# A change to a kernel

A Trainium2 kernel in Tile for eight cores. Each change is traced through the code before it is run; then its result is given, and at the end why.

## The inputs

From the reference program:

~~~python
D_MODEL = 1024
BATCH = 1
SEQ = 1024
DEPTH = 1
CHUNK = 64
Q_BLOCK = 128
PLE_DIM = 256
DEEPNORM_ALPHA = (2 * DEPTH) ** 0.25
DEEPNORM_BETA = (8 * DEPTH) ** -0.25
LN_EPS = 1e-5
RMS_EPS = 1e-6
MIX_WIDTH = D_MODEL
HEAD_DIM = 64
POOL_WIDTH = MIX_WIDTH // 4
POOL_GROUPS = 4
POOL_GROUP_DIM = POOL_WIDTH // POOL_GROUPS
POOL_WINDOWS = (2, 4, 8, 16)
SSD_WIDTH = 3 * MIX_WIDTH // 8
SSD_HEADS = SSD_WIDTH // HEAD_DIM
SSD_GROUPS = 2
SSD_STATE = 128
SSD_CONV = 4
SSD_XBC_WIDTH = SSD_WIDTH + 2 * SSD_GROUPS * SSD_STATE
SB_WIDTH = MIX_WIDTH - POOL_WIDTH - SSD_WIDTH
SB_HEADS = SB_WIDTH // HEAD_DIM
COL_POOL = 0
COL_Z = COL_POOL + POOL_WIDTH
COL_XBC = COL_Z + SSD_WIDTH
COL_DT = COL_XBC + SSD_XBC_WIDTH
COL_Q = COL_DT + SSD_HEADS
COL_K = COL_Q + SB_WIDTH
COL_V = COL_K + SB_WIDTH
IN_COLS = COL_V + SB_WIDTH
D_FF = ((8 * D_MODEL // 3 + 255) // 256) * 256
FFN_CONV = 3
kernel_name = 'hybrid_pool_ssd_stickbreak_deepnorm_trunk'
~~~

The reference program's inputs, by name, type and shape, before any split over the cores:

~~~text
x: bfloat16 [1, 1024, 1024]
p: bfloat16 [1, 1, 1024, 256]
w_in: bfloat16 [1, 1024, 2694]
pool_w: bfloat16 [1, 4, 64, 64]
pool_scale: bfloat16 [1, 256]
ssd_conv_w: bfloat16 [1, 4, 896]
ssd_conv_b: bfloat16 [1, 896]
ssd_dt_bias: bfloat16 [1, 6]
ssd_a_log: bfloat16 [1, 6]
ssd_d: bfloat16 [1, 6]
ssd_norm_w: bfloat16 [1, 384]
w_out: bfloat16 [1, 1024, 1024]
ln1_g: bfloat16 [1, 1024]
ln1_b: bfloat16 [1, 1024]
ffn_w_up: bfloat16 [1, 1024, 5632]
ffn_conv_w: bfloat16 [1, 3, 5632]
ffn_conv_b: bfloat16 [1, 5632]
ffn_w_down: bfloat16 [1, 2816, 1024]
ln2_g: bfloat16 [1, 1024]
ln2_b: bfloat16 [1, 1024]
ple_w_gate: bfloat16 [1, 1024, 1024]
ple_w_proj: bfloat16 [1, 256, 1024]
~~~

## The kernel

This version passes the check below. Parts that the changes do not touch are left out, as marked.

~~~python
from contextlib import ExitStack
import concourse.bass as bass
import concourse.tile as tile
from concourse import mybir
BF = mybir.dt.bfloat16
F32 = mybir.dt.float32
ACT = mybir.ActivationFunctionType
OP = mybir.AluOpType
GROUPS = [list(range(8))]
ALPHA = 2.0 ** 0.25
NEG = -1.0e30
DEP = mybir.DependencyInfo(mybir.DependencyClass.Sync, mybir.DependencyReason.DATA)
_DUMP = ()
def input_shard_spec():
    return {}
def kernel(tc, ins, outs):
    nc = tc.nc
    es = ExitStack()
    ds = bass.ds
    pid_s = nc.sync.partition_id()
    pid_v = nc.vector.partition_id()
    pid_a = nc.scalar.partition_id()
    cst = es.enter_context(tc.sbuf_pool(name="cst", bufs=1))
    wts = es.enter_context(tc.sbuf_pool(name="wts", bufs=1))
    dmp = [0]
    def dump(name, ap, parts=128):
        if name not in _DUMP:
            return
        n = 1
        for d in ap.shape[1:]:
            n *= d
        t = cst.tile([128, 1024], BF, name="dump")
        nc.vector.memset(t[:], 0.0)
        dst = t[0:parts, 0:n]
        names = "abcd"[: len(ap.shape) - 1]
        if len(names) > 1:
            kw = {c: ap.shape[i + 1] for i, c in enumerate(names)}
            dst = dst.rearrange("p (%s) -> p %s" % (" ".join(names), " ".join(names)), **kw)
        nc.vector.tensor_copy(dst, ap)
        nc.sync.dma_start(out=outs[0][0, dmp[0] * 128:(dmp[0] + 1) * 128, :], in_=t[:])
        dmp[0] += 1
    def exchange(out_ap, in_ap, repeat=None, rearrange=None, stream=None):
        with tc.collective(replica_groups=GROUPS, shared_outs=[out_ap], sems=1, stream=stream) as cc:
            inc = cc.remote_dma_broadcast_einops(
                out_ap, in_ap, remote_sem=cc.sems[0], repeat=repeat, rearrange=rearrange)
            cc.wait_inc(cc.sems[0], inc, acquire=[out_ap])
    def after(inst, *earlier):
        for e in earlier:
            tc.add_manual_dep(inst.ins, e.ins.name, DEP, reason="load order")
    pre = []
    def load(out, in_, *gates, depth=3):
        d = nc.sync.dma_start(out=out, in_=in_)
        after(d, *gates)
        if len(pre) >= depth:
            after(d, pre[-depth])
        pre.append(d)
        return d
    x = ins["x"][0]
    win = ins["w_in"][0].rearrange("(k p) c -> p k c", p=128)
    xkv = cst.tile([128, 1024], BF, name="xkv")
    xtok = cst.tile([128, 1024], BF, name="xtok")
    xhal = cst.tile([32, 1024], BF, name="xhal")
    ms = ExitStack()
    ET = mybir.EngineType
    ms.enter_context(tc.manual_schedule(engines={ET.PE, ET.Activation, ET.DVE, ET.Pool, ET.SP}))
    mx = ExitStack()
    mxp = mx.enter_context(tc.sbuf_pool(name="mxp", bufs=1))
    wi = ExitStack()
    wip = wi.enter_context(tc.sbuf_pool(name="wip", bufs=1, side="right"))
    wxa = wip.tile([128, 8, 512], BF, name="wxa")
    wxb = wip.tile([128, 8, 384], BF, name="wxb")
    wdt = wip.tile([128, 8, 6], BF, name="wdt")
    wk = wip.tile([128, 8, 384], BF, name="wk")
    wv = wip.tile([128, 8, 384], BF, name="wv")
    wq = wip.tile([128, 8, 384], BF, name="wq")
    wp = wip.tile([128, 8, 256], BF, name="wp")
    dg = wip.tile([128, 28, 128], BF, name="dg", tag="dgz")
    prmc = cst.tile([28, 128], BF, name="prmc")
    prm = cst.tile([21, 128], BF, name="prm")
    cbr = cst.tile([1, 896], BF, name="cbr")
    hp = cst.tile([128, 3, 6], BF, name="hp")
    pwb = cst.tile([128, 2, 128], BF, name="pwb")
    rows = lambda h: h[:].flatten().rearrange("(t p) -> t p", p=128)
    mhalf = cst.tile([128, 2], F32, name="mhalf")
    nc.vector.memset(mhalf[:], -0.5)
    warm = cst.tile([128, 2], F32, name="warm")
# ... lines 87 to 91 left out
    nc.scalar.dma_start(out=cbr[:], in_=ins["ssd_conv_b"][0:1, :])
    nc.sync.dma_start(out=wxa[:, 0:4, :], in_=win[:, 0:4, 640:1152])
    nc.sync.dma_start(out=xtok[0:64, :], in_=x[ds(pid_s * 64, 64), :])
    nc.sync.dma_start(out=xtok[64:128, :], in_=x[ds(pid_s * 64 + 512, 64), :])
    nc.sync.dma_start(out=xhal[0:16, :], in_=x[ds((pid_s * 64 + 1008) % 1024, 16), :])
    nc.sync.dma_start(out=xhal[16:32, :], in_=x[ds(pid_s * 64 + 496, 16), :])
    nc.sync.dma_start(out=wxa[:, 4:8, :], in_=win[:, 4:8, 640:1152])
    nc.sync.dma_start(out=wxb[:], in_=win[:, :, 1152:1536])
    nc.sync.dma_start(out=xkv[:], in_=x[ds(pid_s * 128, 128), :])
    nc.sync.dma_start(out=wk[:], in_=win[:, :, 1926:2310])
    nc.sync.dma_start(out=wv[:], in_=win[:, :, 2310:2694])
    nc.sync.dma_start(out=wq[:], in_=win[:, :, 1542:1926])
    nc.sync.dma_start(out=hp[:, 2, :], in_=ins["ssd_d"][0].partition_broadcast(128))
    nc.sync.dma_start(out=prm[0:2, :], in_=rows(ins["pool_scale"]))
    nc.sync.dma_start(out=prm[2:5, :], in_=rows(ins["ssd_norm_w"]))
    nc.sync.dma_start(out=prm[5:13, :], in_=rows(ins["ln1_g"]))
    nc.sync.dma_start(out=prm[13:21, :], in_=rows(ins["ln1_b"]))
    wrm = mxp.tile([128, 512], BF, name="wrm")
    nc.vector.memset(wrm[:], 0.0)
    ident = cst.tile([128, 128], BF, name="ident")
    nc.gpsimd.memset(ident[:], 1.0)
    nc.gpsimd.affine_select(out=ident[:], in_=ident[:], compare_op=OP.is_equal, fill=0.0,
                            base=0, pattern=[[-1, 128]], channel_multiplier=1)
    nones = cst.tile([128, 128], BF, name="nones")
    nc.vector.memset(nones[:], -1.0)
    ones = cst.tile([128, 128], F32, name="ones")
    nc.vector.memset(ones[:], 1.0)
    ahi = 1.1875
    al = cst.tile([128, 2, 128], BF, name="al")
    for i, v in enumerate((ahi, ALPHA - ahi)):
        nc.gpsimd.tensor_scalar(al[:, i, :], ident[:], v, None, OP.mult)
    hrow = cst.tile([1, 128], BF, name="hrow")
    nc.vector.memset(hrow[:], 0.5)
    blk = cst.tile([128, 2], F32, name="blk")
    nc.vector.memset(blk[:], 0.0)
    nc.vector.memset(blk[0:64, 0:1], 1.0)
    nc.vector.memset(blk[64:128, 1:2], 1.0)
    nzt = cst.tile([128, 8], F32, name="nzt")
    nc.vector.memset(nzt[:], 1.0)
    nc.vector.memset(nzt[:, 0:1], 0.0)
    nz = cst.tile([128, 1], F32, name="nz")
    nc.vector.tensor_copy(nz[:], nzt[:, ds(pid_v, 1)])
    iz = cst.tile([128, 1], F32, name="iz")
    nc.vector.tensor_scalar(iz[:], nz[:], -1.0, 1.0, OP.mult, OP.add)
    qz = mxp.tile([128, 3, 2, 128], BF, name="qz")
    nc.vector.memset(qz[0:64, :, 1, :], 0.0)
    nc.vector.memset(qz[64:128, :, 0, :], 0.0)
    hsend = mxp.tile([128, 8, 2, 48], BF, name="hsend")
    nc.vector.memset(hsend[:, 0, 0, :], 0.0)
    acc3 = mxp.tile([128, 768], BF, name="acc3")
    accv = acc3[:].rearrange("p (h c) -> p h c", c=128)
    nc.vector.memset(accv[:, :, 0:64], 0.0)
    m1 = cst.tile([128, 128], F32, name="m1")
    nc.gpsimd.affine_select(out=m1[:], in_=ones[:], compare_op=OP.is_gt, fill=0.0,
                            base=0, pattern=[[-1, 128]], channel_multiplier=1)
    nc.gpsimd.memset(m1[64:128, 0:64], 0.0)
    m2 = cst.tile([128, 128], F32, name="m2")
    nc.gpsimd.affine_select(out=m2[:], in_=ones[:], compare_op=OP.is_ge, fill=0.0,
                            base=0, pattern=[[1, 128]], channel_multiplier=-1)
    nc.gpsimd.memset(m2[0:64, 64:128], 0.0)
    ngm = cst.tile([128, 128], BF, name="ngm")
    nc.gpsimd.memset(ngm[:], 0.0)
    nc.gpsimd.affine_select(out=ngm[:], in_=ngm[:], compare_op=OP.is_ge, fill=NEG,
                            base=0, pattern=[[1, 128]], channel_multiplier=-1)
    nc.gpsimd.memset(ngm[0:64, 64:128], NEG)
    wtab = cst.tile([128, 896], BF, name="wtab")
    nc.gpsimd.memset(wtab[:], 0.0)
    nc.gpsimd.affine_select(out=wtab[:], in_=wtab[:], compare_op=OP.is_gt, fill=NEG,
                            base=-384, pattern=[[1, 896]], channel_multiplier=-1)
    ntri = cst.tile([128, 128], BF, name="ntri")
# ... lines 162 to 164 left out
    cnt = cst.tile([128, 2, 64], F32, name="cnt")
# ... lines 166 to 172 left out
    psu = pm.enter_context(tc.psum_pool(name="psu", bufs=2))
    psm = pm.enter_context(tc.psum_pool(name="psm", bufs=3))
    pso = pm.enter_context(tc.psum_pool(name="pso", bufs=1))
    def pt(shape, dt=F32, name="m"):
        return psm.tile(shape, dt, name=name, tag="m")
    def spin(n):
        w = psu.tile([128, 512], F32, name="spin", tag="u")
        for i in range(n):
            nc.tensor.matmul(w[:], lhsT=wrm[:, 0:128], rhs=wrm[:], start=True, stop=True)
# ... lines 182 to 185 left out
    pcc = cst.tile([128, 28], F32, name="pcc")
    nc.vector.tensor_copy(pcc[:], pcv[:])
    dg = wip.tile([128, 28, 128], BF, name="dg", tag="dgz")
# ... lines 189 to 195 left out
    xT = mxp.tile([128, 8, 2, 80], BF, name="xT")
# ... lines 197 to 202 left out
    xTm = mxp.tile([128, 8, 128], BF, name="xTm")
# ... lines 204 to 213 left out
    dtr = mxp.tile([128, 6], F32, name="dtr")
    nc.vector.tensor_add(dtr[:], pdt[:], hp[:, 0, :])
    dt = mxp.tile([128, 6], F32, name="dt")
    nc.scalar.activation(dt[:], dtr[:], ACT.Softplus)
    ea_log = mxp.tile([128, 6], F32, name="ea_log")
# ... lines 219 to 222 left out
    adt = mxp.tile([128, 6], F32, name="adt")
    nc.vector.scalar_tensor_tensor(adt[:], dt[:], -1.0, ea_log[:], OP.mult, OP.mult)
    adt2 = mxp.tile([128, 2, 6], F32, name="adt2")
    for b in range(2):
        nc.vector.tensor_scalar(adt2[:, b, :], adt[:], blk[:, b:b + 1], None, OP.mult)
    adtM = mxp.tile([128, 6, 128], F32, name="adtM", tag="adtM")
    nc.gpsimd.tensor_tensor(adtM[:], m2[:].unsqueeze(1).to_broadcast([128, 6, 128]),
                            adt[:].unsqueeze(2).to_broadcast([128, 6, 128]), OP.mult)
    inv = cst.tile([128, 2, 2, 64], F32, name="inv")
    for t in range(2):
        for hf in range(2):
            w = float((2, 4, 8, 16)[2 * t + hf])
            s = slice(64 * hf, 64 * hf + 64)
            nc.vector.tensor_scalar_min(cnt[s, t, :], cnt[s, t, :], w)
            nc.vector.memset(inv[s, t, :, :], 1.0 / w)
    icnt = cst.tile([128, 2, 64], F32, name="icnt")
    nc.vector.reciprocal(icnt[:], cnt[:])
    nc.vector.tensor_sub(icnt[:], icnt[:], inv[:, :, 0, :])
    nc.vector.scalar_tensor_tensor(inv[:, :, 0, :], icnt[:], iz[:], inv[:, :, 0, :], OP.mult, OP.add)
    u = mxp.tile([128, 7, 2, 67], BF, name="u")
    for t0, eng in ((0, nc.scalar.copy), (3, nc.vector.tensor_copy), (6, nc.scalar.copy)):
        nt = min(3, 7 - t0)
        pxb = pt([128, 3, 2, 67])
        for i in range(nt):
            t = t0 + i
            wx = wxa[:, :, t * 128:(t + 1) * 128] if t < 4 else wxb[:, :, t * 128 - 512:t * 128 - 384]
            for k in range(8):
                nc.tensor.matmul(pxb[:, i, :, :], lhsT=wx[:, k, :], rhs=xT[:, k, :, 13:80],
                                 start=k == 0, stop=k == 7)
        eng(u[:, t0:t0 + nt, :, :], pxb[:, 0:nt, :, :])
    xkT = mxp.tile([128, 8, 128], BF, name="xkT")
    pxk = [psu.tile([128, 4, 128], BF, name="pxk", tag="u") for i in range(2)]
    for k in range(8):
        nc.tensor.transpose(pxk[k // 4][:, k % 4, :], xkv[:, k * 128:(k + 1) * 128], ident[:])
    nc.vector.tensor_copy(xkT[:, 0:4, :], pxk[0][:])
    nc.scalar.copy(xkT[:, 4:8, :], pxk[1][:])
    th = mxp.tile([128, 7, 128], F32, name="th", tag="th")
    xa = mxp.tile([128, 7, 128], BF, name="xa")
    fl = lambda a: a.rearrange("p t c -> p (t c)")
    for t0, t1 in ((0, 4), (4, 7)):
        pc_ = psu.tile([128, 4, 128], F32, name="pconv", tag="u")
        for t in range(t0, t1):
            for j in range(4):
                nc.tensor.matmul(pc_[:, t - t0, :], lhsT=dg[:, j * 7 + t, :], rhs=u[:, t, :, j:j + 64],
                                 start=j == 0, stop=False)
            nc.tensor.matmul(pc_[:, t - t0, :], lhsT=cbr[0:1, t * 128:(t + 1) * 128], rhs=hrow[:], start=False, stop=True)
        nc.scalar.activation(th[:, t0:t1, :], pc_[:, 0:t1 - t0, :], ACT.Tanh)
        nc.vector.scalar_tensor_tensor(fl(xa[:, t0:t1, :]), fl(th[:, t0:t1, :]), 1.0, fl(pc_[:, 0:t1 - t0, :]),
                                       OP.add, OP.mult)
    dump("xa", xa[:])
    kvE = mxp.tile([128, 8, 768], BF, name="kvE")
    srecv = mxp.tile([128, 8, 108], F32, name="srecv")
    hprev = mxp.tile([128, 8, 2, 48], BF, name="hprev")
    ce = ExitStack()
    cc = ce.enter_context(tc.collective(replica_groups=GROUPS, shared_outs=[kvE[:], srecv[:], hprev[:]], sems=3))
    def send(i, out_ap, in_ap, **kw):
        inc = cc.remote_dma_broadcast_einops(out_ap, in_ap, remote_sem=cc.sems[i], **kw)
        cc.wait_inc(cc.sems[i], inc, acquire=[out_ap])
    pk = pt([128, 3, 128])
    for m in range(3):
        for k in range(8):
            nc.tensor.matmul(pk[:, m, :], lhsT=wk[:, k, m * 128:(m + 1) * 128], rhs=xkT[:, k, :],
                             start=k == 0, stop=k == 7)
    kvs = mxp.tile([128, 768], BF, name="kvs")
    ptr = pt([128, 5, 128], BF)
    for t in (3, 4, 0, 1, 2):
        nc.tensor.transpose(ptr[:, t, :], xa[:, t, :], ident[:])
    pdd = pt([128, 4, 6])
    nc.tensor.matmul(pdd[:, 0, :], lhsT=m1[:], rhs=adt[:], start=True, stop=True)
    nc.tensor.matmul(pdd[:, 1, :], lhsT=m2[:], rhs=adt[:], start=True, stop=True)
    nc.tensor.matmul(pdd[:, 2:4, :], lhsT=ones[:], rhs=adt2[:], start=True, stop=True)
    dec = mxp.tile([128, 4, 6], F32, name="dec")
    nc.scalar.activation(dec[:], pdd[:], ACT.Exp)
    tot = dec[:, 2:4, :]
    bch = lambda a: a.unsqueeze(2).to_broadcast([128, 6, 64])
    xst = mxp.tile([128, 6, 64], BF, name="xst")
    nc.vector.tensor_copy(xst[:].rearrange("p h c -> p (h c)"), ptr[:, 0:3, :].rearrange("p t c -> p (t c)"))
    btok = mxp.tile([128, 2, 128], BF, name="btok")
    nc.scalar.copy(btok[:], ptr[:, 3:5, :])
    nc.scalar.copy(kvs[:, 0:384].rearrange("p (m q) -> p m q", m=3), pk[:])
    xdt = mxp.tile([128, 6, 64], BF, name="xdt")
    nc.vector.tensor_tensor(xdt[:], xst[:], bch(dt[:]), OP.mult)
    xdd = mxp.tile([128, 6, 64], BF, name="xdd")
    nc.vector.tensor_tensor(xdd[:], xdt[:], bch(dec[:, 0, :]), OP.mult)
    pcb = pt([128, 2, 128])
    for g in range(2):
        nc.tensor.matmul(pcb[:, g, :], lhsT=xa[:, 3 + g, :], rhs=xa[:, 5 + g, :], start=True, stop=True)
    pv = pt([128, 384])
    for k in range(8):
        nc.tensor.matmul(pv[:], lhsT=xkT[:, k, :], rhs=wv[:, k, :], start=k == 0, stop=k == 7)
    kvd = nc.scalar.copy(kvs[:, 384:768], pv[:])
    ssend = mxp.tile([128, 8, 108], F32, name="ssend")
    nc.vector.tensor_copy(ssend[:, :, 96:108],
                          tot.rearrange("p b h -> p (b h)").unsqueeze(1).to_broadcast([128, 8, 12]))
    for b in range(2):
        pst = pt([128, 384])
        for g in range(2):
            nc.tensor.matmul(pst[:, g * 192:(g + 1) * 192], lhsT=btok[b * 64:b * 64 + 64, g, :],
                             rhs=xdd[b * 64:b * 64 + 64, 3 * g:3 * g + 3, :].rearrange("p h c -> p (h c)"),
                             start=True, stop=True)
        nc.vector.tensor_copy(
            ssend[:, :, b * 48:b * 48 + 48].rearrange("p s (h c) -> p s h c", h=6),
            pst[:].rearrange("p (h s c) -> p s h c", h=6, s=8))
    send(0, kvE[:], kvs[:], repeat="R p f -> S p R f")
    send(1, srecv[:], ssend[:], rearrange="R p S f -> S p R f")
    sst = cc.last_trigger
    cbs = mxp.tile([128, 2, 128], BF, name="cbs")
    nc.vector.tensor_copy(cbs[:], pcb[:])
    pq = pt([128, 3, 128])
    for m in range(3):
        for k in range(8):
            nc.tensor.matmul(pq[:, m, :], lhsT=wq[:, k, m * 128:(m + 1) * 128], rhs=xTm[:, k, :],
                             start=k == 0, stop=k == 7)
    nc.scalar.mul(qz[0:64, :, 0, :], pq[0:64, :, :], 0.125)
    nc.vector.tensor_scalar(qz[64:128, :, 1, :], pq[64:128, :, :], 0.125, None, OP.mult)
    wz = wip.tile([128, 8, 384], BF, name="wz", tag="dgz")
    load(wz[:, 0:4, :], win[:, 0:4, 256:640], sst)
# ... lines 340 to 342 left out
    wo = wts.tile([128, 8, 1024], BF, name="wo")
# ... lines 344 to 346 left out
    wpj = wts.tile([128, 2, 1024], BF, name="wpj")
    for k in range(2):
        load(wpj[:, k, :], ins["ple_w_proj"][0, k * 128:k * 128 + 128, :])
    ptok = cst.tile([128, 256], BF, name="ptok")
    load(ptok[0:64, :], ins["p"][0, 0][ds(pid_s * 64, 64), :])
    load(ptok[64:128, :], ins["p"][0, 0][ds(pid_s * 64 + 512, 64), :])
    wg = wts.tile([128, 8, 1024], BF, name="wg")
# ... lines 354 to 356 left out
    fprm = cst.tile([8, 352], BF, name="fprm")
# ... lines 358 to 363 left out
    wup = wts.tile([128, 8, 2, 352], BF, name="wup")
# ... lines 365 to 368 left out
    E6 = mxp.tile([128, 6, 128], BF, name="E6")
    G6 = mxp.tile([128, 6, 128], BF, name="G6")
# ... lines 371 to 376 left out
    cmask = cst.tile([128, 4, 64], BF, name="cmask")
# ... lines 378 to 382 left out
    xsD = mxp.tile([128, 6, 64], BF, name="xsD")
# ... lines 384 to 386 left out
    pc = cst.tile([128, 21], F32, name="pc")
    nc.vector.tensor_copy(pc[:], pprm[:])
    units = [(7, 6), (5, 4), (3,), (2,), (1,), (0,)]
    def scores(ps, u):
        if len(u) == 2:
            for s, kb in enumerate(u):
# ... lines 393 to 411 left out
    H = lambda L, s: L[:, s * 384:(s + 1) * 384]
# ... lines 413 to 415 left out
    zt = mxp.tile([128, 384], F32, name="zt")
    zg = mxp.tile([128, 384], F32, name="zg")
    u0 = mxp.tile([128, 2, 2, 80], F32, name="u0")
    gp = nc.gpsimd
    pz = pu = None
    for i, un in enumerate(units):
        ps = psu.tile([128, 768], F32, name="ps", tag="u")
        scores(ps, un)
        kept[i] = ps
        L = mxp.tile([128, 768], BF, name="L%d" % i)
        nc.scalar.activation(L[:], ps[:], ACT.Softplus)
        Ls.append(L)
        if i == 1:
            a5 = mxp.tile([128, 384], BF, name="a5")
            nc.vector.tensor_add(a5[:], H(Ls[0], 0), H(Ls[0], 1))
            a4 = mxp.tile([128, 384], BF, name="a4")
# ... lines 432 to 434 left out
            sdec = mxp.tile([128, 6, 8, 16], F32, name="sdec", tag="th")
            ssta = mxp.tile([128, 6, 8, 16], F32, name="ssta", tag="adtM")
            sout = mxp.tile([128, 6, 8, 16], F32, name="sout")
# ... lines 438 to 446 left out
        if 2 <= i < 5:
            nacc = mxp.tile([128, 768], BF, name="acc%d" % (4 - i))
# ... lines 449 to 472 left out
    po = pso.tile([128, 3, 128], F32, name="po")
    def seg(ps, a, b, lhsT, rhs_of):
        c = a
        while c < b:
            e = min(b, (c // 512 + 1) * 512)
            nc.tensor.matmul(ps[:, c:e], lhsT=lhsT, rhs=rhs_of(c, e), start=False, stop=True, skip_group_check=True)
            c = e
    def weights(i):
# ... lines 481 to 483 left out
        else:
            ps = psu.tile([128, 768], F32, name="ps", tag="u")
# ... lines 486 to 494 left out
        W = wpool.tile([128, 768], BF, name="W")
        nc.scalar.activation(W[:], ps[:], ACT.Exp)
        return W
    def values(i, W, first, last):
        un = units[i]
        for h in range(6):
            o = 64 * (h % 2)
            vl = lambda kb: kvE[:, kb, 384 + h * 64:384 + h * 64 + 64]
            def mm(c0, c1, kb, rhs):
                nc.tensor.matmul(po[o:o + 64, h // 2, c0:c1], lhsT=vl(kb), rhs=rhs,
                                 start=first and h < 2, stop=last, skip_group_check=True)
            if len(un) == 2:
                for s, kb in enumerate(un):
                    mm(64, 128, kb, W[:, s * 384 + h * 64:s * 384 + h * 64 + 64])
            else:
                mm(0, 128, un[0], W[:, h * 128:h * 128 + 128])
    mixT = cst.tile([128, 8, 128], BF, name="mixT")
    y1 = mxp.tile([128, 6, 64], F32, name="y1")
    hg = mxp.tile([128, 384], F32, name="hg")
    sq = mxp.tile([128, 384], F32, name="sq")
    ss = mxp.tile([128, 2], F32, name="ss")
    hgn = mxp.tile([128, 384], BF, name="hgn")
    s2 = mxp.tile([128, 2, 2, 80], F32, name="s2")
    s4 = mxp.tile([128, 2, 2, 80], F32, name="s4")
    s8 = mxp.tile([128, 2, 80], F32, name="s8")
    s16 = mxp.tile([128, 2, 80], F32, name="s16")
    pw = mxp.tile([128, 2, 2, 64], F32, name="pw")
    pd = mxp.tile([128, 2, 2, 64], BF, name="pd")
# ... lines 523 to 527 left out
    for t, hf, src in ((0, 0, s2[:, 0]), (0, 1, s4[:, 0]), (1, 0, s8[:]), (1, 1, s16[:])):
# ... lines 529 to 534 left out
    for n, i in enumerate(order):
        Wt[i] = weights(i)
        if n == 0:
            pyd = pt([128, 6, 64])
            for h in range(6):
                nc.tensor.matmul(pyd[:, h, :], lhsT=G6[:, h, :], rhs=xdt[:, h, :], start=h == 0, stop=False, skip_group_check=True)
            nc.tensor.matmul(pyd[:].rearrange("p h c -> p (h c)"), lhsT=ident[:], rhs=xsD[:].rearrange("p h c -> p (h c)"),
                             start=False, stop=True, skip_group_check=True)
        if n == 3:
            pyo = pt([128, 6, 64])
            hpv = hprev[:].rearrange("p r b (h c) -> p b h r c", h=6)
            for b in range(2):
                for h in range(6):
                    nc.tensor.matmul(pyo[b * 64:b * 64 + 64, h, :], lhsT=xa[:, 5 + h // 3, b * 64:b * 64 + 64],
                                     rhs=hpv[:, b, h, :, :], start=True, stop=True, skip_group_check=True)
            nc.vector.tensor_tensor(y1[:], pyo[:], bch(dec[:, 1, :]), OP.mult)
            nc.vector.tensor_tensor(y1[:], y1[:], pyd[:], OP.add)
            dump("y1", y1[:])
            nc.vector.scalar_tensor_tensor(hg[:], y1[:].rearrange("p h c -> p (h c)"), 0.5, zg[:], OP.mult, OP.mult)
            for g in range(2):
                nc.scalar.activation(sq[:, g * 192:(g + 1) * 192], hg[:, g * 192:(g + 1) * 192], ACT.Square,
                                     accum_out=ss[:, g:g + 1])
            nc.vector.tensor_scalar(ss[:], ss[:], 1.0 / 192.0, 1e-6, OP.mult, OP.add)
            gp.tensor_tensor(ss[:], ss[:], mhalf[:], OP.pow)
            for g in range(2):
                nc.vector.tensor_scalar(hgn[:, g * 192:(g + 1) * 192], hg[:, g * 192:(g + 1) * 192], ss[:, g:g + 1],
                                        None, OP.mult)
        if n == 4:
            pmx = pt([128, 2, 128])
            for t in range(2):
                nc.tensor.matmul(pmx[:, t, :], lhsT=pwb[:, t, :], rhs=pd[:, t, :, :].rearrange("p b c -> p (b c)"),
                                 start=True, stop=True)
                nc.vector.tensor_scalar(mixT[:, t, :], pmx[:, t, :], pc[:, t:t + 1], None, OP.mult)
        if n == 5:
            pth = pt([128, 3, 128], BF)
            for t in range(3):
                nc.tensor.transpose(pth[:, t, :], hgn[:, t * 128:(t + 1) * 128], ident[:])
                nc.vector.tensor_scalar(mixT[:, 2 + t, :], pth[:, t, :], pc[:, 2 + t:3 + t], None, OP.mult)
        if n >= 1:
            values(order[n - 1], Wt[order[n - 1]], n == 1, False)
    wi.close()
    ltp = es.enter_context(tc.sbuf_pool(name="ltp", bufs=1, side="right", reuse_waits="tile"))
    bc = ltp.tile([128, 4, 1024], BF, name="bc")
    for i, n in enumerate(("ln1_g", "ln1_b", "ln2_g", "ln2_b")):
        load(bc[:, i, :], ins[n][0].partition_broadcast(128))
    st = cst.tile([128, 2, 6], F32, name="st")
    pwo = [pt([128, 512]) for n in range(2)]
    for n in range(2):
        for i in range(2):
            nc.tensor.matmul(pwo[n][:], lhsT=al[:, i, :], rhs=xtok[:, n * 512:(n + 1) * 512], start=i == 0, stop=False)
    for k in range(5):
        for n in range(2):
            nc.tensor.matmul(pwo[n][:], lhsT=mixT[:, k, :], rhs=wo[:, k, n * 512:(n + 1) * 512], start=False, stop=False)
    values(3, Wt[3], False, True)
    nc.vector.tensor_copy(mixT[:, 5:7, :], po[:, 0:2, :])
    nc.scalar.copy(mixT[:, 7, :], po[:, 2, :])
    dump("mixT", mixT[:])
    for n in range(2):
        for k in range(5, 8):
            nc.tensor.matmul(pwo[n][:], lhsT=mixT[:, k, :], rhs=wo[:, k, n * 512:(n + 1) * 512], start=False, stop=k == 7)
        nc.vector.bn_stats(st[:, n, :], pwo[n][:])
    def ln_scale(st):
        mv = cst.tile([128, 2], F32, name="mv")
        nc.vector.bn_aggr(mv[:], st[:].rearrange("p a b -> p (a b)"))
        rs = cst.tile([128, 1], F32, name="rs")
        nc.vector.tensor_scalar(rs[:], mv[:, 1:2], 1e-5, None, OP.add)
        nc.gpsimd.tensor_tensor(rs[:], rs[:], mhalf[:, 0:1], OP.pow)
        return mv, rs
    pT = cst.tile([128, 2, 128], BF, name="pT")
    pp = pt([128, 2, 128], BF)
    for k in range(2):
        nc.tensor.transpose(pp[:, k, :], ptok[:, k * 128:(k + 1) * 128], ident[:])
    nc.scalar.copy(pT[:], pp[:])
    pj = cst.tile([128, 1024], BF, name="pj")
    ppj = psu.tile([128, 1024], F32, name="ppj", tag="u")
    for n in range(2):
        for k in range(2):
            nc.tensor.matmul(ppj[:, n * 512:(n + 1) * 512], lhsT=pT[:, k, :], rhs=wpj[:, k, n * 512:(n + 1) * 512],
                             start=k == 0, stop=k == 1)
    nc.scalar.copy(pj[:], ppj[:])
    mv, rs = ln_scale(st)
    xh = cst.tile([128, 1024], BF, name="xh")
    x1s = cst.tile([128, 8, 128], BF, name="x1s")
    nmr = cst.tile([128, 1], F32, name="nmr")
    nc.vector.tensor_scalar(xh[:, 0:512], pwo[0][:], mv[:, 0:1], rs[:], OP.subtract, OP.mult)
    nc.vector.scalar_tensor_tensor(nmr[:], mv[:, 0:1], -1.0, rs[:], OP.mult, OP.mult)
    nc.scalar.activation(xh[:, 512:1024], pwo[1][:], ACT.Identity, bias=nmr[:], scale=rs[:])
    for n in range(2):
        for hf in range(2):
            pxh = psu.tile([128, 2, 128], BF, name="pxh", tag="u")
            for i in range(2):
                k = 4 * n + 2 * hf + i
                nc.tensor.transpose(pxh[:, i, :], xh[:, k * 128:(k + 1) * 128], ident[:])
                o, src = x1s[:, k, :], pxh[:, i, :]
                if hf:
                    nc.vector.tensor_scalar(o, src, pc[:, 5 + k:6 + k], pc[:, 13 + k:14 + k], OP.mult, OP.add)
                else:
                    nc.scalar.activation(o, src, ACT.Identity, bias=pc[:, 13 + k:14 + k], scale=pc[:, 5 + k:6 + k])
    dump("x1s", x1s[:])
    ms.close()
    pm.close()
    mx.close()
    fx = es.enter_context(tc.sbuf_pool(name="fx", bufs=1))
    psf = es.enter_context(tc.psum_pool(name="psf", bufs=3))
    psd = es.enter_context(tc.psum_pool(name="psd", bufs=1))
    wdn = [ltp.tile([128, 8, 1024], BF, name="wdn%d" % t) for t in range(2)]
    dsrc = ins["ffn_w_down"][0].rearrange("(r q) c -> r q c", r=8)
    def load_dn(tl, t, *gate):
        n = 128 if t < 2 else 96
        for r in range(0, 8, 2):
            load(tl[0:n, r:r + 2, :], dsrc[r:r + 2, t * 128:t * 128 + n, :].rearrange("r q c -> q r c"),
                 *gate)
    wdn.append(fx.tile([128, 8, 1024], BF, name="wdn2"))
    p1 = psf.tile([128, 3, 8], BF, name="p1", tag="f")
    for t in range(3):
        n = 128 if t < 2 else 96
        nc.tensor.transpose(p1[0:n, t, :], fprm[:, t * 128:t * 128 + n], ident[0:8, 0:8])
    fc = cst.tile([128, 3, 8], F32, name="fc")
    nc.vector.tensor_copy(fc[:, 0:2, :], p1[:, 0:2, :])
    nc.vector.tensor_copy(fc[0:96, 2, :], p1[0:96, 2, :])
    x1E = fx.tile([128, 2, 8, 4, 128], BF, name="x1E", tag="big")
    for b in range(2):
        exchange(x1E[:, b].rearrange("p r k c -> p r (k c)"),
                 x1s[:, 4 * b:4 * b + 4, :].rearrange("p k c -> p (k c)"), repeat="R p f -> S p R f",
                 stream="x1%d" % b)
    x1T = lambda k: x1s[:, k, :]
    sg = fx.tile([128, 1024], F32, name="sg")
    pgt = psf.tile([128, 1024], F32, name="pf", tag="f")
    for n in range(2):
        for k in range(8):
            nc.tensor.matmul(pgt[:, n * 512:(n + 1) * 512], lhsT=x1T(k), rhs=wg[:, k, n * 512:(n + 1) * 512],
                             start=k == 0, stop=k == 7)
    nc.scalar.activation(sg[:], pgt[:], ACT.Tanh, scale=0.5)
    res = fx.tile([128, 1024], F32, name="res")
    nc.vector.scalar_tensor_tensor(res[:], sg[:], 1.0, pj[:], OP.add, OP.mult)
    x1t = fx.tile([128, 1024], F32, name="x1t")
    nc.gpsimd.tensor_tensor(x1t[:], xh[:], bc[:, 0, :], OP.mult)
    nc.gpsimd.tensor_tensor(x1t[:], x1t[:], bc[:, 1, :], OP.add)
    nc.gpsimd.tensor_scalar(x1t[:], x1t[:], ALPHA, None, OP.mult)
    nc.vector.scalar_tensor_tensor(res[:], res[:], 0.5, x1t[:], OP.mult, OP.add)
    cbuf = es.enter_context(tc.sbuf_pool(name="cbuf", bufs=2))
    ffr = []
    for t in range(3):
        n = 128 if t < 2 else 96
        cs = []
        for g in range(2):
            pf = psf.tile([128, 1024], F32, name="pf", tag="f")
            for b in range(2):
                for k in range(8):
                    mm = nc.tensor.matmul(pf[0:n, b * 512:(b + 1) * 512], lhsT=wup[:, k, g, t * 128:t * 128 + n],
                                          rhs=x1E[:, k // 4, :, k % 4, b * 64:(b + 1) * 64], start=k == 0, stop=k == 7)
                    if t == 0 and g == 0 and b == 0 and k == 7:
                        for i in range(3):
                            load_dn(wdn[i], i, mm)
            c = cbuf.tile([128, 1024], F32, name="c%d" % g)
            nc.scalar.activation(c[0:n, :], pf[0:n, :], ACT.Identity, bias=fc[0:n, t, 6 + g:7 + g],
                                 scale=fc[0:n, t, 4 + g:5 + g])
            nc.vector.scalar_tensor_tensor(c[0:n, 1:1024], pf[0:n, 0:1023], fc[0:n, t, 2 + g:3 + g], c[0:n, 1:1024],
                                           OP.mult, OP.add)
            nc.vector.scalar_tensor_tensor(c[0:n, 2:1024], pf[0:n, 0:1022], fc[0:n, t, g:g + 1], c[0:n, 2:1024],
                                           OP.mult, OP.add)
            cs.append(c)
        sl = cbuf.tile([128, 1024], F32, name="sl")
        nc.scalar.activation(sl[0:n, :], cs[0][0:n, :], ACT.Silu)
        asd = fx.tile([128, 8, 2, 64], BF, name="asd%d" % t)
# ... lines 700 to 702 left out
        fr = fx.tile([128, 8, 128], BF, name="ffr%d" % t)
        exchange(fr[0:n], asd[0:n].rearrange("p s b c -> p s (b c)"), rearrange="R p S f -> S p R f",
                 stream="a%d" % t)
        ffr.append(fr)
    pdn = psd.tile([128, 1024], F32, name="pdn")
    for t in range(3):
        n = 128 if t < 2 else 96
        for hf in range(2):
            for r in range(8):
                nc.tensor.matmul(pdn[:, hf * 512:(hf + 1) * 512], lhsT=ffr[t][0:n, r, :],
                                 rhs=wdn[t][0:n, r, hf * 512:(hf + 1) * 512],
                                 start=t == 0 and r == 0, stop=t == 2 and r == 7)
    st2 = cst.tile([128, 2, 6], F32, name="st2")
    for n in range(2):
        s = slice(n * 512, (n + 1) * 512)
        nc.vector.tensor_add(res[:, s], res[:, s], pdn[:, s])
        nc.vector.bn_stats(st2[:, n, :], res[:, s])
    mv, rs = ln_scale(st2)
    fin = fx.tile([128, 1024], BF, name="fin")
    xo = fx.tile([128, 1024], BF, name="xo")
    for n in range(2):
        s = slice(n * 512, (n + 1) * 512)
        nc.vector.tensor_scalar(xo[:, s], res[:, s], mv[:, 0:1], rs[:], OP.subtract, OP.mult)
        nc.vector.tensor_mul(fin[:, s], xo[:, s], bc[:, 2, s])
        nc.vector.tensor_add(fin[:, s], fin[:, s], bc[:, 3, s])
    finE = fx.tile([128, 2, 8, 512], BF, name="finE", tag="big")
    for n in range(2):
        exchange(finE[:, n], fin[:, n * 512:(n + 1) * 512], repeat="R p f -> S p R f", stream="o%d" % n)
        if not _DUMP:
            for b in range(2):
                nc.sync.dma_start(
                    out=outs[0][0, b * 512:(b + 1) * 512, n * 512:(n + 1) * 512].rearrange("(r i) c -> i r c", r=8),
                    in_=finE[b * 64:b * 64 + 64, n])
    es.close()
~~~

## The check

Each version is built for the chip and then run in the instruction-level simulator with its race detector on. The run must end, and the outputs must be finite and agree with the reference within bounds. A version can fail by a data race, a semaphore race, a deadlock, NaN or inf, wrong values, a read of memory that it has not written, or a refusal by the build. The simulator fills memory that was never written with NaN and refuses most reads of bytes that still belong to an earlier tile. Tile gives a tile its slot at its first write; tiles of one tag take their slots in the order in which the code first writes them, while other ready work may be reordered; a deadlock over slots is found when the kernel is built.

## Change 1, to the kernel above

~~~diff
--- before.py
+++ after.py
@@ -2,6 +2,7 @@
 import concourse.bass as bass
 import concourse.tile as tile
 from concourse import mybir
+from concourse.libnrt import CoreAddress, get_dma_mask_from_physical, logical_to_physical_core_id
 BF = mybir.dt.bfloat16
 F32 = mybir.dt.float32
 ACT = mybir.ActivationFunctionType
@@ -120,6 +121,8 @@
     al = cst.tile([128, 2, 128], BF, name="al")
     for i, v in enumerate((ahi, ALPHA - ahi)):
         nc.gpsimd.tensor_scalar(al[:, i, :], ident[:], v, None, OP.mult)
+    idh = cst.tile([128, 128], BF, name="idh")
+    nc.gpsimd.tensor_scalar(idh[:], ident[:], 0.5, None, OP.mult)
     hrow = cst.tile([1, 128], BF, name="hrow")
     nc.vector.memset(hrow[:], 0.5)
     blk = cst.tile([128, 2], F32, name="blk")
@@ -256,6 +259,21 @@
         nc.tensor.transpose(pxk[k // 4][:, k % 4, :], xkv[:, k * 128:(k + 1) * 128], ident[:])
     nc.vector.tensor_copy(xkT[:, 0:4, :], pxk[0][:])
     nc.scalar.copy(xkT[:, 4:8, :], pxk[1][:])
+    pk = pt([128, 3, 128])
+    for m in range(3):
+        for k in range(8):
+            nc.tensor.matmul(pk[:, m, :], lhsT=wk[:, k, m * 128:(m + 1) * 128], rhs=xkT[:, k, :],
+                             start=k == 0, stop=k == 7)
+    kvs = mxp.tile([128, 768], BF, name="kvs")
+    nc.vector.tensor_copy(kvs[:, 0:384].rearrange("p (m q) -> p m q", m=3), pk[:])
+    kvE = mxp.tile([128, 8, 768], BF, name="kvE")
+    srecv = mxp.tile([128, 8, 108], F32, name="srecv")
+    hprev = mxp.tile([128, 8, 2, 48], BF, name="hprev")
+    ce = ExitStack()
+    cc = ce.enter_context(tc.collective(replica_groups=GROUPS, shared_outs=[kvE[:], srecv[:], hprev[:]], sems=3))
+    def send(i, out_ap, in_ap, **kw):
+        inc = cc.remote_dma_broadcast_einops(out_ap, in_ap, remote_sem=cc.sems[i], **kw)
+        cc.wait_inc(cc.sems[i], inc, acquire=[out_ap])
     th = mxp.tile([128, 7, 128], F32, name="th", tag="th")
     xa = mxp.tile([128, 7, 128], BF, name="xa")
     fl = lambda a: a.rearrange("p t c -> p (t c)")
@@ -269,21 +287,13 @@
         nc.scalar.activation(th[:, t0:t1, :], pc_[:, 0:t1 - t0, :], ACT.Tanh)
         nc.vector.scalar_tensor_tensor(fl(xa[:, t0:t1, :]), fl(th[:, t0:t1, :]), 1.0, fl(pc_[:, 0:t1 - t0, :]),
                                        OP.add, OP.mult)
+        if t0 == 0:
+            pv = pt([128, 384])
+            for k in range(8):
+                nc.tensor.matmul(pv[:], lhsT=xkT[:, k, :], rhs=wv[:, k, :], start=k == 0, stop=k == 7)
+            kvd = nc.scalar.copy(kvs[:, 384:768], pv[:])
+            send(0, kvE[:], kvs[:], repeat="R p f -> S p R f")
     dump("xa", xa[:])
-    kvE = mxp.tile([128, 8, 768], BF, name="kvE")
-    srecv = mxp.tile([128, 8, 108], F32, name="srecv")
-    hprev = mxp.tile([128, 8, 2, 48], BF, name="hprev")
-    ce = ExitStack()
-    cc = ce.enter_context(tc.collective(replica_groups=GROUPS, shared_outs=[kvE[:], srecv[:], hprev[:]], sems=3))
-    def send(i, out_ap, in_ap, **kw):
-        inc = cc.remote_dma_broadcast_einops(out_ap, in_ap, remote_sem=cc.sems[i], **kw)
-        cc.wait_inc(cc.sems[i], inc, acquire=[out_ap])
-    pk = pt([128, 3, 128])
-    for m in range(3):
-        for k in range(8):
-            nc.tensor.matmul(pk[:, m, :], lhsT=wk[:, k, m * 128:(m + 1) * 128], rhs=xkT[:, k, :],
-                             start=k == 0, stop=k == 7)
-    kvs = mxp.tile([128, 768], BF, name="kvs")
     ptr = pt([128, 5, 128], BF)
     for t in (3, 4, 0, 1, 2):
         nc.tensor.transpose(ptr[:, t, :], xa[:, t, :], ident[:])
@@ -299,7 +309,6 @@
     nc.vector.tensor_copy(xst[:].rearrange("p h c -> p (h c)"), ptr[:, 0:3, :].rearrange("p t c -> p (t c)"))
     btok = mxp.tile([128, 2, 128], BF, name="btok")
     nc.scalar.copy(btok[:], ptr[:, 3:5, :])
-    nc.scalar.copy(kvs[:, 0:384].rearrange("p (m q) -> p m q", m=3), pk[:])
     xdt = mxp.tile([128, 6, 64], BF, name="xdt")
     nc.vector.tensor_tensor(xdt[:], xst[:], bch(dt[:]), OP.mult)
     xdd = mxp.tile([128, 6, 64], BF, name="xdd")
@@ -307,10 +316,6 @@
     pcb = pt([128, 2, 128])
     for g in range(2):
         nc.tensor.matmul(pcb[:, g, :], lhsT=xa[:, 3 + g, :], rhs=xa[:, 5 + g, :], start=True, stop=True)
-    pv = pt([128, 384])
-    for k in range(8):
-        nc.tensor.matmul(pv[:], lhsT=xkT[:, k, :], rhs=wv[:, k, :], start=k == 0, stop=k == 7)
-    kvd = nc.scalar.copy(kvs[:, 384:768], pv[:])
     ssend = mxp.tile([128, 8, 108], F32, name="ssend")
     nc.vector.tensor_copy(ssend[:, :, 96:108],
                           tot.rearrange("p b h -> p (b h)").unsqueeze(1).to_broadcast([128, 8, 12]))
@@ -323,7 +328,6 @@
         nc.vector.tensor_copy(
             ssend[:, :, b * 48:b * 48 + 48].rearrange("p s (h c) -> p s h c", h=6),
             pst[:].rearrange("p (h s c) -> p s h c", h=6, s=8))
-    send(0, kvE[:], kvs[:], repeat="R p f -> S p R f")
     send(1, srecv[:], ssend[:], rearrange="R p S f -> S p R f")
     sst = cc.last_trigger
     cbs = mxp.tile([128, 2, 128], BF, name="cbs")
@@ -564,18 +568,20 @@
             for t in range(2):
                 nc.tensor.matmul(pmx[:, t, :], lhsT=pwb[:, t, :], rhs=pd[:, t, :, :].rearrange("p b c -> p (b c)"),
                                  start=True, stop=True)
+            for t in range(2):
                 nc.vector.tensor_scalar(mixT[:, t, :], pmx[:, t, :], pc[:, t:t + 1], None, OP.mult)
         if n == 5:
             pth = pt([128, 3, 128], BF)
             for t in range(3):
                 nc.tensor.transpose(pth[:, t, :], hgn[:, t * 128:(t + 1) * 128], ident[:])
+            for t in range(3):
                 nc.vector.tensor_scalar(mixT[:, 2 + t, :], pth[:, t, :], pc[:, 2 + t:3 + t], None, OP.mult)
         if n >= 1:
             values(order[n - 1], Wt[order[n - 1]], n == 1, False)
     wi.close()
     ltp = es.enter_context(tc.sbuf_pool(name="ltp", bufs=1, side="right", reuse_waits="tile"))
-    bc = ltp.tile([128, 4, 1024], BF, name="bc")
-    for i, n in enumerate(("ln1_g", "ln1_b", "ln2_g", "ln2_b")):
+    bc = ltp.tile([128, 2, 1024], BF, name="bc")
+    for i, n in enumerate(("ln2_g", "ln2_b")):
         load(bc[:, i, :], ins[n][0].partition_broadcast(128))
     st = cst.tile([128, 2, 6], F32, name="st")
     pwo = [pt([128, 512]) for n in range(2)]
@@ -606,12 +612,12 @@
         nc.tensor.transpose(pp[:, k, :], ptok[:, k * 128:(k + 1) * 128], ident[:])
     nc.scalar.copy(pT[:], pp[:])
     pj = cst.tile([128, 1024], BF, name="pj")
-    ppj = psu.tile([128, 1024], F32, name="ppj", tag="u")
+    ppj = [pt([128, 512]) for n in range(2)]
     for n in range(2):
         for k in range(2):
-            nc.tensor.matmul(ppj[:, n * 512:(n + 1) * 512], lhsT=pT[:, k, :], rhs=wpj[:, k, n * 512:(n + 1) * 512],
+            nc.tensor.matmul(ppj[n][:], lhsT=pT[:, k, :], rhs=wpj[:, k, n * 512:(n + 1) * 512],
                              start=k == 0, stop=k == 1)
-    nc.scalar.copy(pj[:], ppj[:])
+    spin(6)
     mv, rs = ln_scale(st)
     xh = cst.tile([128, 1024], BF, name="xh")
     x1s = cst.tile([128, 8, 128], BF, name="x1s")
@@ -622,14 +628,17 @@
     for n in range(2):
         for hf in range(2):
             pxh = psu.tile([128, 2, 128], BF, name="pxh", tag="u")
-            for i in range(2):
-                k = 4 * n + 2 * hf + i
+            ks = [4 * n + 2 * hf + i for i in range(2)]
+            for i, k in enumerate(ks):
                 nc.tensor.transpose(pxh[:, i, :], xh[:, k * 128:(k + 1) * 128], ident[:])
+            for i, k in enumerate(ks):
                 o, src = x1s[:, k, :], pxh[:, i, :]
                 if hf:
+                    nc.scalar.activation(o, src, ACT.Identity, bias=pc[:, 13 + k:14 + k], scale=pc[:, 5 + k:6 + k])
+                else:
                     nc.vector.tensor_scalar(o, src, pc[:, 5 + k:6 + k], pc[:, 13 + k:14 + k], OP.mult, OP.add)
-                else:
-                    nc.scalar.activation(o, src, ACT.Identity, bias=pc[:, 13 + k:14 + k], scale=pc[:, 5 + k:6 + k])
+    for n in range(2):
+        nc.scalar.copy(pj[:, n * 512:(n + 1) * 512], ppj[n][:])
     dump("x1s", x1s[:])
     ms.close()
     pm.close()
@@ -664,14 +673,14 @@
         for k in range(8):
             nc.tensor.matmul(pgt[:, n * 512:(n + 1) * 512], lhsT=x1T(k), rhs=wg[:, k, n * 512:(n + 1) * 512],
                              start=k == 0, stop=k == 7)
+    pdn = psd.tile([128, 1024], F32, name="pdn")
+    for k in range(8):
+        for i in range(2):
+            nc.tensor.matmul(pdn[:, k * 128:(k + 1) * 128], lhsT=x1T(k), rhs=al[:, i, :],
+                             start=k % 4 == 0 and i == 0, stop=False, skip_group_check=True)
     nc.scalar.activation(sg[:], pgt[:], ACT.Tanh, scale=0.5)
-    res = fx.tile([128, 1024], F32, name="res")
-    nc.vector.scalar_tensor_tensor(res[:], sg[:], 1.0, pj[:], OP.add, OP.mult)
-    x1t = fx.tile([128, 1024], F32, name="x1t")
-    nc.gpsimd.tensor_tensor(x1t[:], xh[:], bc[:, 0, :], OP.mult)
-    nc.gpsimd.tensor_tensor(x1t[:], x1t[:], bc[:, 1, :], OP.add)
-    nc.gpsimd.tensor_scalar(x1t[:], x1t[:], ALPHA, None, OP.mult)
-    nc.vector.scalar_tensor_tensor(res[:], res[:], 0.5, x1t[:], OP.mult, OP.add)
+    ple = fx.tile([128, 1024], BF, name="ple")
+    nc.vector.scalar_tensor_tensor(ple[:], sg[:], 1.0, pj[:], OP.add, OP.mult)
     cbuf = es.enter_context(tc.sbuf_pool(name="cbuf", bufs=2))
     ffr = []
     for t in range(3):
@@ -704,33 +713,51 @@
         exchange(fr[0:n], asd[0:n].rearrange("p s b c -> p s (b c)"), rearrange="R p S f -> S p R f",
                  stream="a%d" % t)
         ffr.append(fr)
-    pdn = psd.tile([128, 1024], F32, name="pdn")
+    for n in range(2):
+        nc.tensor.matmul(pdn[:, n * 512:(n + 1) * 512], lhsT=idh[:], rhs=ple[:, n * 512:(n + 1) * 512],
+                         start=False, stop=False, skip_group_check=True)
     for t in range(3):
         n = 128 if t < 2 else 96
         for hf in range(2):
             for r in range(8):
                 nc.tensor.matmul(pdn[:, hf * 512:(hf + 1) * 512], lhsT=ffr[t][0:n, r, :],
                                  rhs=wdn[t][0:n, r, hf * 512:(hf + 1) * 512],
-                                 start=t == 0 and r == 0, stop=t == 2 and r == 7)
+                                 start=False, stop=t == 2 and r == 7, skip_group_check=True)
     st2 = cst.tile([128, 2, 6], F32, name="st2")
     for n in range(2):
+        nc.vector.bn_stats(st2[:, n, :], pdn[:, n * 512:(n + 1) * 512])
+    mv, rs = ln_scale(st2)
+    fin = [fx.tile([128, 512], BF, name="fin%d" % n) for n in range(2)]
+    xo = [fx.tile([128, 512], BF, name="xo%d" % n) for n in range(2)]
+    nc.vector.tensor_scalar(xo[0][:], pdn[:, 0:512], mv[:, 0:1], rs[:], OP.subtract, OP.mult)
+    for n in range(2):
         s = slice(n * 512, (n + 1) * 512)
-        nc.vector.tensor_add(res[:, s], res[:, s], pdn[:, s])
-        nc.vector.bn_stats(st2[:, n, :], res[:, s])
-    mv, rs = ln_scale(st2)
-    fin = fx.tile([128, 1024], BF, name="fin")
-    xo = fx.tile([128, 1024], BF, name="xo")
-    for n in range(2):
-        s = slice(n * 512, (n + 1) * 512)
-        nc.vector.tensor_scalar(xo[:, s], res[:, s], mv[:, 0:1], rs[:], OP.subtract, OP.mult)
-        nc.vector.tensor_mul(fin[:, s], xo[:, s], bc[:, 2, s])
-        nc.vector.tensor_add(fin[:, s], fin[:, s], bc[:, 3, s])
-    finE = fx.tile([128, 2, 8, 512], BF, name="finE", tag="big")
-    for n in range(2):
-        exchange(finE[:, n], fin[:, n * 512:(n + 1) * 512], repeat="R p f -> S p R f", stream="o%d" % n)
-        if not _DUMP:
-            for b in range(2):
-                nc.sync.dma_start(
-                    out=outs[0][0, b * 512:(b + 1) * 512, n * 512:(n + 1) * 512].rearrange("(r i) c -> i r c", r=8),
-                    in_=finE[b * 64:b * 64 + 64, n])
+        if n:
+            nc.vector.tensor_scalar(xo[1][:], pdn[:, s], mv[:, 0:1], rs[:], OP.subtract, OP.mult)
+        nc.vector.tensor_mul(fin[n][:], xo[n][:], bc[:, 0, s])
+        nc.vector.tensor_add(fin[n][:], fin[n][:], bc[:, 1, s])
+    finE = [fx.tile([128, 8, 512], BF, name="finE%d" % n, tag="fin%d" % n) for n in range(2)]
+    def store(n, r, src):
+        for b in range(2):
+            dst = outs[0][0, b * 512:(b + 1) * 512, n * 512:(n + 1) * 512].rearrange("(r i) c -> i r c", r=8)
+            nc.sync.dma_start(out=dst[:, r, :], in_=src[b * 64:b * 64 + 64])
+    masks = {}
+    with tc.collective(replica_groups=GROUPS, shared_outs=[f[:] for f in finE], sems=2, stream="out") as cc:
+        for arm in tc.SwitchCoreId([mybir.EngineType.Pool, mybir.EngineType.SP], n=128):
+            rank = arm.logical % 8
+            base = arm.logical - rank
+            root = logical_to_physical_core_id(base, arm.node_id_4)
+            to = CoreAddress.from_physical(root)
+            mask = lambda c: get_dma_mask_from_physical(logical_to_physical_core_id(c, arm.node_id_4), root)
+            if rank:
+                for n in range(2):
+                    cc.remote_dma(finE[n][:, rank, :], fin[n][:], remote_sem=cc.sems[n], pid=to.pnc,
+                                  routing_id=to.rid, dma_engine_mask=mask(arm.logical))
+            else:
+                total = sum(bin(mask(base + r)).count("1") for r in range(1, 8))
+                for n in range(2):
+                    cc.wait_inc(cc.sems[n], total, acquire=[finE[n][:]])
+                for n in range(2):
+                    store(n, 0, fin[n][:])
+                    store(n, slice(1, 8), finE[n][:, 1:8, :])
     es.close()
~~~

### Trace

1. Hunks in order.
- Import of `CoreAddress` and two helpers.
- `idh`: new bf16 [128,128] in `cst`, 256 B per partition.
- `pk`, `kvs`, `kvE`, `srecv`, `hprev` and the collective move above the convolution. `pv` and `send(0)` move inside its first trip. The K copy changes from ACT to DVE.
- `pmx` and `pth` loops are split.
- `bc` shrinks to 2 rows, 4 KiB.
- `ppj` leaves tag `u` for two tiles of tag `m`. `spin(6)` is added.
- ACT and DVE swap on `pxh`; the `pj` copies come last.
- `pdn` is seeded early with x1; `ple` is added through `idh`; `res` and `x1t` go.
- `fin`, `xo`, `finE` become lists; `finE` gets tag `"fin%d"`. The output becomes a gather to rank 0 and a store from there.

2. Does the early K path read anything unwritten? `xkT` is written by the DVE copy and the ACT copy just above. `wk` and `wv` have their loads near the top. `kvs[:, 0:384]` is written by DVE and `kvs[:, 384:768]` by ACT, both before `send(0, kvE[:], kvs[:], ...)`. The converted operands are PSUM reads and bf16 SBUF writes, which DVE may do. The closure `send` is defined before the loop. Closed.

3. Slots of tag `m`, bufs=3, in the new order: three `pxb`, then `pk`, `pv`, `ptr`, `pdd`, `pcb`, `pst`, `pst`. `pk` ends at its DVE copy and `pv` at `kvd`, neither needing a later PE tile. The two `pconv` tiles rotate in tag `u` as before. ACT runs Tanh(0:4), `kvd`, Tanh(4:7), with inputs produced earlier on PE. No cycle.

4. Can `ppj` lock the PE? `pwo[0]`, `pwo[1]` and `pp` hold the three slots. `pp` frees after `nc.scalar.copy(pT[:], pp[:])`, so `ppj[0]` takes that bank. `ppj[1]` needs `pwo[0]`, whose last reader is the DVE line `xh[:, 0:512]`, written later in the code. That line needs `st`, `mv`, `rs`, all made by DVE and Pool from finished `pwo`. PE stalls while DVE proceeds, and the bank is released. The final `pxh` transposes follow, and then the `pj` copies on ACT free both. It resolves.

5. `spin(6)` takes one tag `u` slot, writes with `start=True` and has no reader; `wrm` was memset. The `pxh` tiles then rotate. With `hf`=0 DVE reads k=0,1; with `hf`=1 ACT reads k=2,3. Each `pxh` is read by one engine after both transposes. Scalars `pc[:, 5+k]` and `pc[:, 13+k]` keep their roles. Closed.

6. The `pdn` seed. `lhsT=x1T(k)` is [channel, token] and `rhs=al[:, i, :]` is a scaled identity, so the output is ALPHA·x1 at columns 128k. Banks: k=0..3 is bytes 0..2047, k=4..7 the next 2048. At k=0,i=0 `start` clears bank 0; k=0,i=1 adds; k=1,i=0 finds clear bits and overwrites; k=1,i=1 adds. k=4 repeats this in bank 1, and k=7,i=1 adds last. The Trainium skill's PSUM page gives this idiom: `first_mm` only on the first matmul of the bank, disjoint columns afterwards. All four quadrants are written each time.

7. Could the freed scheduler put k=1 before k=0? `ms.close()` precedes this. Tile gives two TensorE instructions in one bank queue order, and the TensorE page says matmuls complete in program order. After that the two `idh` matmuls add 0.5·`ple`, then 24 down-projection matmuls per half add with `start=False`. The sum equals the old `res` plus `pdn`, with bf16 rounding of x1 and `ple` only. PSUM: `psf` 3×2 banks plus `psd` 2 banks is 8.

8. The norm. `bn_stats` reads `pdn[:, 0:512]` and `pdn[:, 512:1024]`, one bank each. `bc[:, 0, s]` is now ln2_g and `bc[:, 1, s]` ln2_b, matching the loads. Each DVE instruction takes one PSUM tensor at most. Sound.

9. Slots of the output tiles. The tiles are `fx.tile([128, 512], BF, name="fin%d" % n)` without a tag, and `fx.tile([128, 8, 512], BF, name="finE%d" % n, tag="fin%d" % n)`, in `fx` with bufs=1. Which tag does an untagged tile get? The passing code decides: `fr = fx.tile(..., name="ffr%d" % t)` keeps three tiles alive through one variable in this bufs=1 pool, and `wdn%d` keeps two alive in a comprehension in `ltp`, also with bufs=1. These need separate slots, so the tag follows `name`. Then `fin[0]` has tag `fin0`, and so does `finE[0]`; likewise `fin1`.

10. Lifetimes in tag `fin0`, one slot of 8 KiB. `fin[0]` takes it at `tensor_mul(fin[n][:], ...)`. Its last readers are `cc.remote_dma(finE[n][:, rank, :], fin[n][:], ...)` and, on rank 0, `store(n, 0, fin[n][:])`. `finE[0]` needs the slot when the collective takes it as `shared_outs` or, at the latest, at that same `remote_dma`. So the instruction that writes `finE[0]` waits for the release of `fin[0]`, which waits for that instruction and for the store behind it. Reordering cannot help: the edge is from one instruction to itself. `finE[1]` and `fin[1]` repeat it.

11. Could `finE` be granted elsewhere? bufs=1 gives no second slot, and the old code used tag `big`, whose earlier holder `x1E` was finished. Nothing printed releases `fin[n]` early.

12. Remaining places. The gather sends from ranks 1..7 into `finE[n][:, rank, :]`; rank 0 waits for `total` per semaphore, the popcounts of seven masks, before reading `finE[n][:, 1:8, :]`; slice 0 is never read. `store` shapes: `dst[:, 0, :]` is [64,512] and so is `fin[n][b*64:...]`. Only rank 0 writes `outs[0]`; whether other ranks' outputs are examined is not printed. How increments match popcounts the Trainium skill does not say for this call.

13. Weighing. The arithmetic and early PSUM changes hold. The tag shared by `fin[n]` and `finE[n]` forms a slot cycle on every schedule, provided untagged tiles take their name as tag, and it would be met at build, before any run-time doubt of step 12. The forecast is a deadlock over slots.

Verdict before the run: it deadlocks (chance of passing: 30 in 100).

### Result

The version deadlocked.

~~~text
concourse.bass_interp.DeadlockException: Deadlock detected!
Tile finE0_1328 (needed by I-1331, InstRemoteDMABroadcastHostgenTriggerAnt from kernel.py::745) is waiting for a slot of tag 'fin0' of pool 'fx' (bufs=1); all of that tag's slots are held by fin0_1318.
Tile finE1_1329 (needed by I-1331, InstRemoteDMABroadcastHostgenTriggerAnt from kernel.py::745) is waiting for a slot of tag 'fin1' of pool 'fx' (bufs=1); all of that tag's slots are held by fin1_1319.
If the tiles on a line above must be live at the same time, raise bufs= for their tag or give some of them another tag.
Core 0, ins I-1333, BassTileSwitchBlock from kernel.py::746 deadlocked waiting for instruction I-1331, InstRemoteDMABroadcastHostgenTriggerAnt from kernel.py::745 to complete in instruction I-1333
Core 0, ins I-1721, BassTilePoolBoundary (release boundary of pool fx) from kernel.py::763 deadlocked waiting for instruction I-1627, InstDMACopy from kernel.py::743 to complete in instruction I-1721
Core 0, ins I-1721, BassTilePoolBoundary (release boundary of pool fx) from kernel.py::763 deadlocked waiting for instruction I-1602, InstRemoteWaitInc from kernel.py::759 to complete in instruction I-1721
Core 0, ins I-1721, BassTilePoolBoundary (release boundary of pool fx) from kernel.py::763 deadlocked waiting for instruction I-1577, InstRemoteDMAHostgenTriggerAnt from kernel.py::754 to complete in instruction I-1721
Core 0, ins I-1721, BassTilePoolBoundary (release boundary of pool fx) from kernel.py::763 deadlocked waiting for instruction I-1552, InstRemoteDMAHostgenTriggerAnt from kernel.py::754 to complete in instruction I-1721
Co
~~~

## Trying a fix

Step 10 found it: `finE0_1328` and `finE1_1329` need tags `fin0` and `fin1`, `bufs=1`, held by `fin0_1318` and `fin1_1319`. I-1331, on line 745, is the collective's opening trigger, ahead of the sends. One `finE` in the finished `x1E`'s tag `big` separates them. The message is cut.

~~~diff
--- before.py
+++ after.py
@@ -737,5 +737,5 @@
         nc.vector.tensor_mul(fin[n][:], xo[n][:], bc[:, 0, s])
         nc.vector.tensor_add(fin[n][:], fin[n][:], bc[:, 1, s])
-    finE = [fx.tile([128, 8, 512], BF, name="finE%d" % n, tag="fin%d" % n) for n in range(2)]
+    finE = fx.tile([128, 2, 8, 512], BF, name="finE", tag="big")
     def store(n, r, src):
         for b in range(2):
@@ -743,5 +743,5 @@
             nc.sync.dma_start(out=dst[:, r, :], in_=src[b * 64:b * 64 + 64])
     masks = {}
-    with tc.collective(replica_groups=GROUPS, shared_outs=[f[:] for f in finE], sems=2, stream="out") as cc:
+    with tc.collective(replica_groups=GROUPS, shared_outs=[finE[:, n] for n in range(2)], sems=2, stream="out") as cc:
         for arm in tc.SwitchCoreId([mybir.EngineType.Pool, mybir.EngineType.SP], n=128):
             rank = arm.logical % 8
@@ -752,12 +752,12 @@
             if rank:
                 for n in range(2):
-                    cc.remote_dma(finE[n][:, rank, :], fin[n][:], remote_sem=cc.sems[n], pid=to.pnc,
+                    cc.remote_dma(finE[:, n, rank, :], fin[n][:], remote_sem=cc.sems[n], pid=to.pnc,
                                   routing_id=to.rid, dma_engine_mask=mask(arm.logical))
             else:
                 total = sum(bin(mask(base + r)).count("1") for r in range(1, 8))
                 for n in range(2):
-                    cc.wait_inc(cc.sems[n], total, acquire=[finE[n][:]])
+                    cc.wait_inc(cc.sems[n], total, acquire=[finE[:, n]])
                 for n in range(2):
                     store(n, 0, fin[n][:])
-                    store(n, slice(1, 8), finE[n][:, 1:8, :])
+                    store(n, slice(1, 8), finE[:, n, 1:8, :])
     es.close()
~~~

The tile needs 2·8·512·2 = 16 KiB per partition, exactly the size of `x1E`, whose last readers are the up-projection matmuls before `fin` is written. Tags `fin0` and `fin1` shrink to 1 KiB each, so space falls. The opening trigger then waits on finished work only. The remaining risks are the hidden ones in the gather: popcounts against real increments, the arms' waits, and outputs stored by rank 0 alone. Chance of passing: 70 in 100.

The patched version was refused by the build.

~~~text
ValueError: After the barrier signal I-1330 (kernel.py:745), a core can reach the end of the program without waiting for the barrier (by arm 4 of any switch_core_id). On that path, issue one of the tc.collective's transfers or signals, or call its wait_entry_barrier.
~~~

### A second try, on top of the first

The first try's cause held: both tag lines are gone, and a fault that the deadlock hid now shows. I-1330, from the `with tc.collective(...)` line 745, signals the barrier, and the message wants every path after it to wait. Arms with `rank` nonzero issue `cc.remote_dma`. The `else` arms issue only `cc.wait_inc`, which declares a count and executes nothing, and the stores, which are no transfers of the collective. So a core taking rank 0's branch can end without consuming the barrier. The message's arm 4 is likely such an arm, numbered by physical core rather than by `arm.logical`. The change brought this in with its receive-only root. The repair has to supply a barrier wait there, the named `wait_entry_barrier`, over the two shared halves of `finE`.

~~~diff
--- before.py
+++ after.py
@@ -755,4 +755,5 @@
                                   routing_id=to.rid, dma_engine_mask=mask(arm.logical))
             else:
+                cc.wait_entry_barrier(synchronizes=[finE[:, n] for n in range(2)])
                 total = sum(bin(mask(base + r)).count("1") for r in range(1, 8))
                 for n in range(2):
~~~

Every arm now either sends or waits for the entry barrier, so the refusal should go. All eight cores signal on line 745 before the switch, so the root's wait can be met, and it needs no data from a peer's send. Risks: the form that `synchronizes` takes is not printed, arm 4 may be another kind of arm, and the popcount totals and the root-only outputs are still untested. Chance of passing: 62 in 100.

The patched version passed the check.

The run confirms both repairs: `finE` in tag `big` and the entry wait in rank 0's arm pass together, though the reading of arm 4 stays a guess and the patched version was not run on a chip. The patch cures both faults. It gives up two separate `finE` tiles, and the opening now needs the slot of `x1E`. The check also accepts the popcount totals and rank 0 storing alone. No other place shows the slip.

## Why change 1 failed

The rule that decides the first fault comes from the message: tiles that must be live together need more bufs or different tags. Before the change, `finE` took tag `big`, whose holder `x1E` had no reader left, and `fin` kept a tag of its own.

The second fault has a rule of its own: once a core has signalled a collective's entry barrier, every path to the program's end has to wait on it, through a transfer, a signal or the named wait. Before the change every core ran the same `exchange` calls, each with a broadcast of its own, so no path lacked one.

On a chip. The build stops while the instructions are being ordered, so no program exists and nothing reaches a chip.

The trace in hindsight. The forecast of the trace was right, and steps 9 and 10 decided it: name as tag, one slot, both tiles live. Step 11 already pointed at tag `big`, which the patched version uses.

Step 10 is false in "the edge is from one instruction to itself". The instruction that waits is the collective's opening. The readers of `fin` are other instructions, inside the switch, whose block waits for that opening. The circle has at least three members.

Step 7 is false in "with bf16 rounding of x1 and `ple` only". `al` is also bf16, and its second part, `ALPHA - ahi`, about 0.0017, is rounded too.

The result of the change settles step 13's proviso about untagged tiles. Step 12's doubts, the popcount totals and rank 0 alone storing, are met by the last run as far as the check goes. Step 12 misses that the receive-only arm has nothing that waits on the entry barrier. The build refused exactly that once the deadlock was gone.

To carry over. When a change gives a new tile an explicit tag in a bufs=1 pool, compare it with the names of untagged tiles there, and check that the earlier holder's last reader does not stand behind the first instruction that needs the new tile, including a collective's opening with `shared_outs`. When a collective's sends stand in the arms of a switch, check that every path to the end of the program, one through an arm which only receives included, issues a transfer or a signal of the collective or waits on its entry barrier.
